# A change to a kernel

A Trainium2 kernel in raw Bass for eight cores. Each change is traced through the code before it is run; then its result is given, and at the end why.

## The inputs

From the reference program:

~~~python
D_MODEL = 1024
BATCH = 32
SEQ = 256
DEPTH = 2
DEC_BATCH = 8
DEC_SEQ = 4096
PAST_LEN = 256
GRID_W = 64
N_EVEN = (DEPTH + 1) // 2
N_ODD = DEPTH // 2
EPS = 1e-6
MLA_HEADS = 4
Q_LORA = 256
KV_LORA = 128
QK_NOPE = 128
QK_ROPE = 64
V_DIM = 128
MLA_WIDTH = MLA_HEADS * V_DIM
ROPE_THETA = 10000.0
Q_BLOCK = 128
POOL_WINDOWS = (2, 4, 8, 16)
POOL_GROUP = 128
POOL_WIDTH = len(POOL_WINDOWS) * POOL_GROUP
MIX_WIDTH_AB = MLA_WIDTH + POOL_WIDTH
SPLITS_AB = (Q_LORA, Q_LORA + KV_LORA, Q_LORA + KV_LORA + QK_ROPE,
             Q_LORA + KV_LORA + QK_ROPE + MLA_WIDTH,
             Q_LORA + KV_LORA + QK_ROPE + MLA_WIDTH + POOL_WIDTH)
IN_AB = Q_LORA + KV_LORA + QK_ROPE + MLA_WIDTH + 2 * POOL_WIDTH
CHUNK = 128
SGU_GROUPS = 4
C_WIDTH = D_MODEL
SGU_GROUP_DIM = C_WIDTH // SGU_GROUPS
IN_C = 3 * C_WIDTH
def setup_inputs(seed: int = 0) -> dict:
    key = jax.random.key(seed)
    ks = jax.random.split(key, 32)
    f32 = jnp.float32
    def nrm(k, shape, s=1.0):
        return jax.random.normal(k, shape, f32) * s
    def gain(k, shape):
        return 1.0 + 0.02 * jax.random.normal(k, shape, f32)
    D = D_MODEL
    return {
        "x_prompt": nrm(ks[0], (BATCH, SEQ, D)),
        "x_sample": nrm(ks[1], (DEC_BATCH, DEC_SEQ, D)),
        "cache_ckv": nrm(ks[2], (DEC_BATCH, N_EVEN, PAST_LEN, KV_LORA)),
        "cache_kpe": nrm(ks[3], (DEC_BATCH, N_EVEN, PAST_LEN, QK_ROPE)),
        "c": nrm(ks[4], (DEC_BATCH, D)),
        "c_ctx": nrm(ks[5], (D,)),
        "w_ada": nrm(ks[6], (DEPTH, D, 3 * D), 0.5 * D ** -0.5),
        "b_ada": nrm(ks[7], (DEPTH, 3 * D), 0.01),
        "norm_pre": gain(ks[8], (DEPTH, D)),
        "norm_post": gain(ks[9], (DEPTH, D)),
        "w_in_ap": nrm(ks[10], (N_EVEN, D, IN_AB), D ** -0.5),
        "q_norm": gain(ks[11], (N_EVEN, Q_LORA)),
        "w_uq": nrm(ks[12], (N_EVEN, Q_LORA, MLA_HEADS * (QK_NOPE + QK_ROPE)), Q_LORA ** -0.5),
        "kv_norm": gain(ks[13], (N_EVEN, KV_LORA)),
        "w_ukv": nrm(ks[14], (N_EVEN, KV_LORA, MLA_HEADS * (QK_NOPE + V_DIM)), KV_LORA ** -0.5),
        "w_pool": nrm(ks[15], (N_EVEN, len(POOL_WINDOWS), POOL_GROUP, POOL_GROUP), POOL_GROUP ** -0.5),
        "pool_scale": gain(ks[16], (N_EVEN, POOL_WIDTH)),
        "w_out_ap": nrm(ks[17], (N_EVEN, MIX_WIDTH_AB, D), MIX_WIDTH_AB ** -0.5),
        "w_in_c": nrm(ks[18], (N_ODD, D, IN_C), D ** -0.5),
        "sgu_ln_g": gain(ks[19], (N_ODD, C_WIDTH)),
        "sgu_ln_b": nrm(ks[20], (N_ODD, C_WIDTH), 0.01),
        "w_s": nrm(ks[21], (N_ODD, SGU_GROUPS, CHUNK, CHUNK), CHUNK ** -0.5),
        "b_s": gain(ks[22], (N_ODD, SGU_GROUPS, CHUNK)),
        "w_out_c": nrm(ks[23], (N_ODD, C_WIDTH, D), C_WIDTH ** -0.5),
    }
~~~

## The kernel

This version passes the check below. Parts that the changes do not touch are left out, as marked.

~~~python
import math
from contextlib import ExitStack
import numpy as np
import concourse.bass as bass
import concourse.mybir as mybir
from concourse.bass_utils import run_bass_kernel_spmd
F32 = mybir.dt.float32
BF16 = mybir.dt.bfloat16
AF = mybir.ActivationFunctionType
ALU = mybir.AluOpType
D = 1024
NCORES = 8
S_T = 4096
P_SEQ = 4
P_T = 256
PAST = 256
EPS = 1e-6
SM_SCALE = 192.0 ** -0.5
POOL_W = (2, 4, 8, 16)
QL0, KV0, KPE0, GA0, PI0, GB0 = 0, 256, 384, 448, 960, 1472
N_SB = S_T // 512
N_BLOCKS = N_SB + P_SEQ * P_T // 512
N_CACHED = (S_T + PAST) // 128
N_KEYS = N_CACHED + P_SEQ * P_T // 128
ARENA, ARENA_END = 16512, 229344
S_SLOTS = (2, 3)
def block(b):
    sample = b < N_SB
    return dict(b=b, sample=sample, j=0 if sample else 1, key0=4 * b if sample else N_CACHED + 4 * (b - N_SB))
def make_plan():
    n = dict(s0=0, s1=0, s2=0, s3=0, o=0, m=0, rs=0, sq=0, xn=0, kd=0, t=0, u=0, g=0, q=0, p=0, qt=0, st=0, ada=0, adad=0,
             unit=0, tail=0, a=0, a2=0, a3=0, v=0, vn=0, ug=0, sv=0, d=0, d2=0, h=0)
    plan = []
    rot = [0]
    def stage(k, adds=None, slot=False, **kw):
        if slot:
            sl = rot[0] % 4
            rot[0] += 1
            kw.update(sl=sl, sn=n["s%d" % sl])
            adds = dict(adds or {}, **{"s%d" % sl: 1})
        plan.append(dict(n, k=k, **kw))
        for name, by in (adds or {}).items():
            n[name] += by
        return plan[-1]
    def spots(k, last):
        return [(s["sl"], s["sn"] + 1) for s in plan if s["k"] == k][-last:]
    def norm1(b):
        stage("norm1", {"rs": 1, "sq": 4, "xn": 4}, **block(b))
    def trans1(b):
        for p in range(2):
            stage("trans1", {"t": 1}, slot=True, p=p, **block(b))
    def gates1(B):
        for p in range(2):
            stage("gate", {"g": 1}, slot=True, p=p, p_sl=(), **B)
    def pooled(b, u_sl, sb_sl):
        for p in range(2):
            stage("pool", {"p": 1}, slot=True, p=p, u_sl=u_sl[2 * b:2 * b + (3 if b + 1 < N_SB else 2)], g_sl=sb_sl[2 * b:2 * b + 2], **block(b))
    stage("setup")
    rot[0] = 2
    stage("ada0", slot=True)
    norm1(0)
    trans1(0)
    stage("ada0fin", slot=True)
    for sl, v in spots("trans1", 2):
        stage("evac1", sl=sl, sn=v - 1, p=int((sl, v) == spots("trans1", 1)[0]), **block(0))
    u_sl, sb_sl = [], []
    for b in range(N_BLOCKS):
        B = block(b)
        stage("prefetch1", **B)
        t_sl = spots("trans1", 2)
        for p in range(2):
            stage("k", {"rs": 1, "sq": 4, "kd": 1}, slot=True, p=p, t_sl=t_sl, **B)
        if b == 0:
            gates1(B)
            stage("foldq", slot=True)
            for p in range(4):
                stage("foldu", slot=True, p=p)
        for p in range(2):
            stage("u", {"u": 1}, slot=True, p=p, fold_sl=spots("foldu", 4), **B)
        u_sl = spots("u", 2 * N_BLOCKS)
        if b + 1 < N_BLOCKS:
            norm1(b + 1)
        if b:
            gates1(B)
        stage("qt", {"qt": 1}, slot=True, **B)
        if b == 0:
            stage("cache", slot=True)
        if b:
            pooled(b - 1, u_sl, sb_sl)
        p_sl = spots("pool", 2)
        for p in range(2, 4):
            stage("gate", {"g": 1}, slot=True, p=p, p_sl=spots("pool", 2), **B)
            sb_sl.append(spots("gate", 1)[0])
        if b + 1 < N_BLOCKS:
            trans1(b + 1)
        else:
            pooled(b, u_sl, sb_sl)
        for p in range(3):
            stage("q", {"q": 1}, slot=True, p=p, qt_sl=spots("qt", 1), fold_sl=spots("foldq", 1), **B)
        stage("store1", {"st": 1}, sa_sl=spots("gate", 4)[:2], q_sl=spots("q", 3), p_sl=p_sl, **B)
    stage("end1", p_sl=spots("pool", 2), q_sl=spots("q", 3))
    s_slots = (rot[0] % 4, (rot[0] + 1) % 4)
    assert s_slots == S_SLOTS, s_slots
# ... lines 104 to 111 left out
    def scores(f):
        if f < len(flat):
            i, u, jk = flat[f]
            sl = s_slots[f % 2]
            stage("s", {"s%d" % sl: 1}, f=f, i=i, jk=jk, sl=sl, sn=n["s%d" % sl], first=jk == 0 and u["hp"] == 0 and u["seq"] == 0,
                  hp=u["hp"] if u["sample"] else jk, **{k: u[k] for k in ("b", "sample", "seq", "key0")})
    def tail(f):
        for k, i, u, h, fin in later.pop(f, []):
            stage(k, {"m": 1}, i=i, h=h, **u)
            if fin:
                stage("store2", {"tail": 1}, **u)
                if u["b"] + 2 < N_SB:
                    stage("load2", **block(u["b"] + 2))
# ... lines 125 to 131 left out
        last = jk == u["steps"] - 1
# ... lines 133 to 152 left out
    def out1(b, t, o_end=0, m_end=0):
        stage("a", {"rs": 1, "sq": 1, "a": 1}, slot=True, t=t, o_end=o_end, m_end=m_end, **block(b))
        return plan[-1]
    def out2(s):
        stage("a2", {"rs": 1, "sq": 1, "a2": 1}, psl=s["sl"], psn=s["sn"], prs=s["rs"], t=s["t"], **block(s["b"]))
        return plan[-1]
    def out3(s):
        stage("a3", {"a3": 1}, prs=s["rs"], t=s["t"], **block(s["b"]))
    def fin1(b, t):
        stage("d", {"rs": 1, "sq": 1, "d": 1}, slot=True, t=t, **block(b))
        return plan[-1]
    def fin2(s):
        stage("d2", {"d2": 1}, psl=s["sl"], psn=s["sn"], prs=s["rs"], t=s["t"], **block(s["b"]))
    def trans3(b):
        for p in range(2):
            stage("trans3", {"h": 1}, slot=True, p=p, **block(b))
    def trans3t(t):
        stage("trans3t", slot=True, t=t, **block(0))
        return [(plan[-1]["sl"], plan[-1]["sn"] + 1)]
    def vals(b, t, t_sl=None):
        stage("v", {"rs": 1, "v": 1}, slot=True, t=t, t_sl=t_sl or spots("trans3", 2), **block(b))
        return plan[-1]
    def vnorm(s):
        stage("vn", {"vn": 1}, prs=s["rs"], t=s["t"], pv=s["v"], **block(s["b"]))
    def ug(b, c):
        stage("ug", {"ug": 1}, slot=True, c=c, **block(b))
    def sv(b, c):
        stage("sv", {"sv": 1}, slot=True, c=c, **block(b))
# ... lines 181 to 267 left out
def build_program():
    nc = bass.Bass("TRN2", target_bir_lowering=False)
    def din(name, shape):
        return nc.dram_tensor(name, list(shape), F32, kind="ExternalInput").ap()
    def dout(name, shape):
        return nc.dram_tensor(name, list(shape), F32, kind="ExternalOutput").ap()
    xs = din("xs", [S_T, D])
    xp = din("xp", [P_SEQ * P_T, D])
    cckv = din("cckv", [PAST, 128])
    ckpe = din("ckpe", [PAST, 64])
    condT = din("condT", [128, 8, 2])
    w_ada0s = din("w_ada0s", [D, D])
# ... lines 280 to 313 left out
    q_d = nc.dram_tensor("q_d", [N_BLOCKS, 128, 6, 512], BF16, kind="Internal").ap()
    sa_d = nc.dram_tensor("sa_d", [N_BLOCKS, 128, 4, 512], F32, kind="Internal").ap()
    mix_d = nc.dram_tensor("mix_d", [N_BLOCKS, 128, 8, 512], BF16, kind="Internal").ap()
    gp_d = nc.dram_tensor("gp_d", [2, 2, D], F32, kind="Internal").ap()
    sc_d = nc.dram_tensor("sc_d", [2, D], F32, kind="Internal").ap()
    with ExitStack() as es:
        where = [ARENA]
        def at(name, shape, dt):
            size = int(np.prod(shape[1:])) * (4 if dt == F32 else 2)
            t = nc.alloc_sbuf_tensor_at("sb_" + name, list(shape), dt, offset=where[0])
            where[0] += -(-size // 32) * 32
            return t
        ident = at("ident", [128, 128], BF16)
# ... lines 327 to 340 left out
        Gc = [at("Gc%d" % l, [128, 8, 2], F32) for l in range(2)]
        Sc = [mod0[:, 0], mod1[:, 1]]
# ... lines 343 to 347 left out
        ms = at("ms", [128, 8, 4], F32)
        epsd = at("epsd", [128, 8, 4], F32)
        rstd = at("rstd", [128, 8, 4], F32)
# ... lines 351 to 355 left out
        ckv_aug = at("ckv_aug", [128, N_KEYS, 130], BF16)
        kpeT = at("kpeT", [128, N_KEYS * 128], BF16)
        phase1 = where[0]
        x1 = at("x1", [128, 8, D], F32)
        xn = at("xn", [128, 4, D], BF16)
        hT = at("hT", [128, 8, 512], BF16)
        W_k = at("W_k", [128, 8, 448], BF16)
        W_g = at("W_g", [128, 8, 1024], BF16)
        W_u = at("W_u", [128, 8, 512], BF16)
        W_q = at("W_q", [128, 2, 6, 128], BF16)
        junk1 = at("junk1", [128, 2, D], BF16)
# ... lines 367 to 375 left out
        stage0 = where[0]
# ... lines 377 to 379 left out
        where[0] = stage0
        ada_f0 = at("ada_f0", [128, 8, D], F32)
        where[0] = stage0 + 36864
        temps = where[0]
        where[0] = phase1 + 40960
        ada_r = at("ada_r", [128, D], F32)
        where[0] = temps
# ... lines 387 to 389 left out
        ropeT = at("ropeT", [128, 2, 512], F32)
        ropeK = at("ropeK", [128, 4, 128], F32)
        qt = at("qt", [128, 2, 2, 512], F32)
        end1 = where[0]
        where[0] = rope0
        qpp = at("qpp", [128, 2, 2, 512], BF16)
        where[0] = temps
        W_piT = at("W_piT", [128, 4, D], BF16)
        W_pool = at("W_pool", [128, 4, 128], BF16)
        W_uqT = at("W_uqT", [128, 4, 256], BF16)
        W_ukT = at("W_ukT", [128, 4, 128], BF16)
        W_pef = at("W_pef", [128, 2, 2, 128], F32)
        where[0] = end1 - 8192
        sc0 = at("sc0", [128, 2, D], F32)
        where[0] = phase1 + 16384
        ada_f1 = at("ada_f1", [128, 4, D], F32)
        where[0] = phase1 + 32768 + 8192 + 8192 + 7168
        ada_f2 = at("ada_f2", [128, 4, D], F32)
        ada_j0 = at("ada_j0", [128, 2, D], BF16)
        ada_p = [ada_f2[:, 0], ada_f2[:, 1], ada_f1[:, 0], ada_f1[:, 1]] + [ada_f0[:, 2 * i] for i in range(4)]
        ada_d = [ada_f2[:, 2], ada_f2[:, 3], ada_f1[:, 2], ada_f1[:, 3]] + [ada_f0[:, 2 * i + 1] for i in range(4)]
        where[0] = phase1
        q2 = at("q2", [128, 2, 6, 512], BF16)
        sa2 = at("sa2", [128, 2, 4, 512], F32)
        where[0] = phase1 + 32768
        PT = at("PT", [128, 4, D], BF16)
        where[0] = phase1 + 40960
# ... lines 417 to 428 left out
        where[0] = ARENA_END - 81920 - 4096
# ... lines 430 to 436 left out
        where[0] = early3
# ... lines 438 to 441 left out
        where[0] = base
# ... lines 443 to 460 left out
        SL = [es.enter_context(nc.psum_tensor("ps_%d" % i, [128, 1024], F32)) for i in range(4)]
        SLb = [s[:].bitcast(BF16) for s in SL]
# ... lines 463 to 466 left out
        def sem(name):
            return es.enter_context(nc.semaphore("s_" + name))
        full = [sem("full%d" % i) for i in range(4)]
        free = [sem("free%d" % i) for i in range(4)]
        full_o, free_o, full_m, free_m = sem("full_o"), sem("free_o"), sem("full_m"), sem("free_m")
        cond_in, small_in, pef_in, ident_in, foldq_in, foldu_in = sem("cond_in"), sem("small_in"), sem("pef_in"), sem("ident_in"), sem("foldq_in"), sem("foldu_in")
        wk_in, wga_in, wg_in, cache_in, wuv_in, ws_in = sem("wk_in"), sem("wga_in"), sem("wg_in"), sem("cache_in"), sem("wuv_in"), sem("ws_in")
        bands_in, w_out_in, w_inc_in, w_outc_in = sem("bands_in"), sem("w_out_in"), sem("w_inc_in"), sem("w_outc_in")
        adap_in, adad_in = [sem("adap_in%d" % i) for i in range(8)], [sem("adad_in%d" % i) for i in range(8)]
        adap_done, mods_ok, ident2_in = sem("adap_done"), sem("mods_ok"), sem("ident2_in")
        sct_ok, mod0_ok = sem("sct_ok"), sem("mod0_ok")
        x_in = [sem("x_in%d" % i) for i in range(2)]
        ropeT_in, ropeK_in = sem("ropeT_in"), sem("ropeK_in")
        sq_ok, rstd_ok, eps_ok, dve_step = sem("sq_ok"), sem("rstd_ok"), sem("eps_ok"), sem("dve_step")
        xn_ok, kd_ok, q_ok, w_ok = sem("xn_ok"), sem("kd_ok"), sem("q_ok"), sem("w_ok")
        kv_out = sem("kv_out")
        mixp_out = sem("mixp_out")
        qpp_out, qpp_in = sem("qpp_out"), sem("qpp_in")
# ... lines 485 to 495 left out
        plan, total = make_plan()
# ... lines 497 to 500 left out
        w_outc_v = w_out_c.rearrange("(k p) n -> p k n", p=128)
        def rows(b, t0, nt, src, dst=False):
            r0 = b * 512 + t0 * 128 if b < N_SB else (b - N_SB) * 512 + t0 * 128
            ap = (xs if b < N_SB else xp) if src == "x" else (ys if b < N_SB else yp)
            return ap[r0:r0 + nt * 128, :].rearrange("(t p) c -> p t c", p=128)
        def key_tile(a, t):
            return (a["key0"] + t) * 128
        def O_acc(n_, width=129):
            return O_bank[n_ // 3][:, (n_ % 3) * 130:(n_ % 3) * 130 + width]
        def sync_program():
            e = nc.sync
            for a in plan:
# ... lines 513 to 516 left out
                elif k == "ada0":
                    for i in range(8):
                        e.dma_start(out=ada_p[i], in_=w_ada0s[i * 128:(i + 1) * 128, :]).then_inc(adap_in[i], 16)
                        e.dma_start(out=ada_d[i], in_=w_ada0b[i]).then_inc(adad_in[i], 16)
                    e.wait_ge(sct_ok, 3)
                    e.dma_start(out=sc_d.rearrange("j c -> (j c)").unsqueeze(0), in_=sc0[0:1].rearrange("p j c -> p (j c)")).then_inc(sc_out, 16)
                    e.dma_start(out=W_pef[:], in_=w_qpe[:]).then_inc(pef_in, 16)
                    e.dma_start(out=ropeK[:], in_=rope_k[0:512].rearrange("(t p) c -> p t c", p=128)).then_inc(ropeK_in, 16)
                    e.dma_start(out=ropeT[:], in_=rope_t[:, :, 0:512]).then_inc(ropeT_in, 16)
                    e.wait_ge(foldu_in, 32)
                    for t in range(4):
                        e.dma_start(out=x1[:, 4 + t, :], in_=rows(1, t, 1, "x")[:, 0, :]).then_inc(x_in[1], 16)
                elif k == "prefetch1":
                    b = a["b"]
                    if b + 2 < N_BLOCKS:
                        e.wait_ge(xn_ok, 4 * (b + 1))
                        for t in range(4):
                            e.dma_start(out=x1[:, (b % 2) * 4 + t, :], in_=rows(b + 2, t, 1, "x")[:, 0, :]).then_inc(x_in[b % 2], 16)
                    if b + 1 < N_SB:
                        e.wait_ge(kd_ok, 2 * (b + 1))
                        e.dma_start(out=ropeK[:], in_=rope_k[(b + 1) * 512:(b + 2) * 512].rearrange("(t p) c -> p t c", p=128)).then_inc(ropeK_in, 16)
                    if b >= N_SB:
                        r0 = (b - N_SB) * 512
                        e.wait_ge(kd_ok, 2 * (b + 1))
                        e.dma_start(out=nckv[r0:r0 + 512].rearrange("(t p) c -> p t c", p=128), in_=ckv_f[:]).then_inc(kv_out, 16)
                        e.dma_start(out=nkpe[r0:r0 + 512].rearrange("(t p) c -> p t c", p=128), in_=kpe_f[:]).then_inc(kv_out, 16)
                elif k == "store1":
                    b = a["b"]
# ... lines 545 to 554 left out
                    if a["sample"]:
                        e.wait_ge(q_ok, 2 * (b + 1))
                        e.dma_start(out=q_d[b, :, 0:4], in_=qb[:, b % 2, 0:4]).then_inc(q_out[b % 2], 16)
                    for h in range(4):
                        pe_d = q_d[b, (h % 2) * 64:(h % 2 + 1) * 64, 4 + h // 2].rearrange("(f i) c -> i f c", f=2)
                        e.dma_start(out=pe_d, in_=qb[32 * h:32 * h + 32, b % 2, 4:6]).then_inc(q_out[b % 2] if a["sample"] else qpp_out, 16)
                    if b + 1 < N_SB:
                        e.dma_start(out=ropeT[:], in_=rope_t[:, :, (b + 1) * 512:(b + 2) * 512]).then_inc(ropeT_in, 16)
                    if b == N_BLOCKS - 2:
                        e.wait_ge(xn_ok, 4 * N_BLOCKS)
                        e.wait_ge(q_out[0], 80)
                        e.wait_ge(sa_out[0], 16)
                        e.dma_start(out=q2[:, 0], in_=q_d[0]).then_inc(q2_in[0], 16)
# ... lines 568 to 645 left out
        def tensor_program():
            e = nc.tensor
            def over_k(out, lhs, rhs, last):
                for kk in range(8):
                    ins = e.matmul(out, lhs(kk), rhs(kk), start=kk == 0, stop=kk == 7)
                if last is not None:
                    ins.then_inc(last)
            for a in plan:
# ... lines 654 to 678 left out
                elif k == "foldu":
                    if a["p"] == 0:
                        e.wait_ge(foldu_in, 32)
                    for i in range(2):
                        c0 = (2 * a["p"] + i) * 128
                        for g in range(4):
                            ins = e.matmul(S[:, i * 512 + g * 128: i * 512 + (g + 1) * 128], W_piT[:, g, c0:c0 + 128], W_pool[:, g, :],
                                           start=True, stop=True)
                    ins.then_inc(done)
                elif k == "trans1":
                    if a["b"] == 0:
                        e.wait_ge(ident_in, 16)
                    e.wait_ge(xn_ok, 4 * (a["b"] + 1))
                    for c in range(4):
                        for t in range(4):
                            ins = e.transpose(Sb[:, (c * 4 + t) * 128:(c * 4 + t + 1) * 128],
                                              xn[:, t, (4 * a["p"] + c) * 128:(4 * a["p"] + c + 1) * 128], ident[:])
                    ins.then_inc(done)
                elif k == "k":
                    if a["b"] == 0:
                        e.wait_ge(wk_in, 128)
                    for sl, v in a["t_sl"]:
                        e.wait_ge(free[sl], v)
                    for i in range(2):
                        t = 2 * a["p"] + i
                        over_k(S[:, i * 512:i * 512 + 448], lambda kk: hT[:, kk, t * 128:(t + 1) * 128], lambda kk: W_k[:, kk, :],
                               done if i else None)
                elif k == "u":
                    if a["u"] == 0:
                        for sl, v in a["fold_sl"]:
# ... lines 709 to 802 left out
                elif k == "pv":
# ... lines 804 to 806 left out
                    P_ = PT[:, a["f"] % 4]
# ... lines 808 to 894 left out
        def scalar_program():
            e = nc.scalar
            def square(out, src, scale, sq, col):
                if sq >= 2:
                    e.wait_ge(sq_ok, sq - 1)
                e.activation(out=out, in_=src, func=AF.Square, scale=scale, accum_out=col).then_inc(sq_ok)
            for a in plan:
                k = a["k"]
                r = a["rs"] % 8
                if k == "setup":
                    for dst, src in ((badac0, b_ada0), (badac1, b_ada1), (nprec, npre_c), (npostc, npost_c), (qnc, qnorm_c), (lngc, ln_gc),
                                     (lnbc, ln_bc), (psc, pscale_c)):
                        e.dma_start(out=dst[:], in_=src[:]).then_inc(small_in, 16)
                    e.dma_start(out=kvn_bc[:], in_=kvn.partition_broadcast(128)).then_inc(small_in, 16)
                    e.dma_start(out=id2[:], in_=id2_d[:]).then_inc(ident2_in, 16)
                    for t in range(4):
                        e.dma_start(out=x1[:, t, :], in_=rows(0, t, 1, "x")[:, 0, :]).then_inc(x_in[0], 16)
                    e.wait_ge(cond_in, 32)
                    e.activation(out=scT[:], in_=condc[:], func=AF.Silu).then_inc(sct_ok)
                    for j in range(2):
                        e.activation(out=sc0[:, j], in_=sc0[:, j], func=AF.Silu).then_inc(sct_ok)
                elif k == "norm1":
                    p = a["b"] % 2
                    e.wait_ge(x_in[p], 64 * (a["b"] // 2 + 1))
                    for t in range(4):
                        square(junk1[:, (a["sq"] + t) % 2], x1[:, 4 * p + t, :], 1.0 / 32.0, a["sq"] + t, ms[:, r, t:t + 1])
                elif k == "ada0fin":
                    e.wait_ge(full[2], 1)
                    e.activation(out=ada_r[0:2, :], in_=SL[2][0:2, :], func=AF.Identity).then_inc(free[2])
                elif k == ("trans1" if a.get("b") else "evac1") and a["p"] == 0:
                    if a["b"] == 0:
                        e.wait_ge(mod0_ok, 1)
                    e.wait_ge(full[a["sl"]], a["sn"] + 1)
                    for c in range(4):
                        ins = e.activation(out=hT[:, c, :], in_=SLb[a["sl"]][:, c * 512:(c + 1) * 512], func=AF.Identity,
                                           scale=Gc[0][:, c, a["j"]:a["j"] + 1], bias=Sc[0][:, c, a["j"]:a["j"] + 1])
                    ins.then_inc(free[a["sl"]])
                elif k == "k":
                    e.wait_ge(full[a["sl"]], a["sn"] + 1)
                    for i in range(2):
                        for n_, (c0, w) in enumerate(((0, 256), (256, 128))):
# ... lines 936 to 938 left out
                elif k == "foldu":
                    e.wait_ge(full[a["sl"]], a["sn"] + 1)
                    e.activation(out=W_u[:, 2 * a["p"]:2 * a["p"] + 2, :].rearrange("p k c -> p (k c)"), in_=SL[a["sl"]][:],
                                 func=AF.Identity).then_inc(free[a["sl"]])
# ... lines 943 to 1001 left out
        def vector_program():
            e = nc.vector
            steps = [0]
            def step(ins):
                ins.then_inc(dve_step)
                steps[0] += 1
            def after_step():
                e.wait_ge(dve_step, steps[0])
            def modulation(i):
                e.wait_ge(sct_ok, 3)
                e.wait_ge(adad_in[i], 16)
                for j in range(2):
                    if i:
                        e.wait_ge(mods_ok, 2 * i - 1 + j)
                    e.scalar_tensor_tensor(out=ada_j0[:, j], in0=ada_d[i], scalar=1.0, in1=sc0[:, j], op0=ALU.mult, op1=ALU.mult,
                                           accum_out=mod0[:, 0, i, j:j + 1]).then_inc(mods_ok)
            for a in plan:
# ... lines 1019 to 1043 left out
                elif k == "foldq":
# ... lines 1045 to 1050 left out
                    for m in range(2):
                        ins = e.tensor_scalar(out=W_q[:, m, 4:6, :].rearrange("p h c -> p (h c)"), in0=W_pef[:, m].rearrange("p h c -> p (h c)"),
                                              scalar1=qnc[:, m:m + 1], scalar2=None, op0=ALU.mult)
                        ins.then_inc(w_ok)
                    e.wait_ge(free[sl], sn + 1)
                elif k == "norm1":
                    p, r = a["b"] % 2, a["rs"]
                    e.wait_ge(rstd_ok, r + 1)
                    for t in range(4):
                        e.tensor_scalar(out=xn[:, t, :], in0=x1[:, 4 * p + t, :], scalar1=rstd[:, r % 8, t:t + 1], scalar2=None,
                                        op0=ALU.mult).then_inc(xn_ok)
                elif k == ("trans1" if a.get("b") else "evac1") and a["p"] == 1:
                    e.wait_ge(full[sl], sn + 1)
                    for c in range(4):
                        ins = e.tensor_scalar(out=hT[:, 4 + c, :], in0=Sb[:, c * 512:(c + 1) * 512], scalar1=Gc[0][:, 4 + c, a["j"]:a["j"] + 1],
                                              scalar2=Sc[0][:, 4 + c, a["j"]:a["j"] + 1], op0=ALU.mult, op1=ALU.add)
                    ins.then_inc(free[sl])
                elif k == "k":
                    p, r = a["p"], a["rs"]
                    sample = a["sample"]
                    if p == 0 and a["b"] == N_SB + 1:
                        e.wait_ge(kv_out, 32)
                    e.wait_ge(rstd_ok, r + 1)
                    for i in range(2):
                        t = 2 * p + i
# ... lines 1076 to 1082 left out
                    if sample:
                        if p == 0:
                            e.wait_ge(ropeK_in, 16 * (a["b"] + 1))
                        C, R = ropeK[:, 2 * p:2 * p + 2, 0:64], ropeK[:, 2 * p:2 * p + 2, 64:128]
# ... lines 1087 to 1292 left out
        def gpsimd_program():
            e = nc.gpsimd
            def root(src, r, w):
                e.tensor_scalar(out=epsd[:, r % 8, 0:w], in0=src, scalar1=EPS, scalar2=None, op0=ALU.add).then_inc(eps_ok)
                e.wait_ge(eps_ok, r + 2)
                e.tensor_tensor(out=rstd[:, r % 8, 0:w], in0=epsd[:, r % 8, 0:w], in1=mhalf[:, 0:w], op=ALU.pow).then_inc(rstd_ok)
            for a in plan:
# ... lines 1300 to 1307 left out
                elif k == "ada0":
                    e.wait_ge(adap_done, 6)
                    e.wait_ge(mods_ok, 8)
                    for kk in range(8):
                        e.dma_start(out=W_g[:, kk, 0:512], in_=w_g_v[:, kk, 0:512]).then_inc(wga_in, 16)
                    e.dma_start(out=W_pool[:], in_=w_pool[:]).then_inc(foldu_in, 16)
                    e.dma_start(out=W_piT[:], in_=w_piT[:]).then_inc(foldu_in, 16)
                elif k == "norm1":
                    e.wait_ge(sq_ok, a["sq"] + 4)
                    root(ms[:, a["rs"] % 8, 0:4], a["rs"], 4)
                    if a["b"] == 0:
                        for kk in range(8):
                            e.dma_start(out=W_g[:, kk, 512:1024], in_=w_g_v[:, kk, 512:1024]).then_inc(wg_in, 16)
                        e.dma_start(out=ckv_aug[:, N_CACHED - 2:N_CACHED, 0:128], in_=cckv.rearrange("(t p) c -> p t c", p=128)).then_inc(cache_in, 16)
                        for d in range(2):
# ... lines 1323 to 1325 left out
                elif k == "k":
                    e.wait_ge(sq_ok, a["sq"] + 4)
                    root(ms[:, a["rs"] % 8, 0:4], a["rs"], 4)
                elif k == "end1":
# ... lines 1330 to 1353 left out
def _host_constants():
    ident = np.eye(128, dtype=np.float32)
    T = 512
    bands = np.zeros((128, 4, 416), np.float32)
    t = np.arange(T)
    for g, w in enumerate(POOL_W):
        lo = np.clip(t - w // 2, 0, T)
        hi = np.clip(t + w - w // 2, 0, T)
        A = np.zeros((T, T), np.float64)
# ... lines 1363 to 1375 left out
    C = np.concatenate([np.cos(ar), np.cos(ac)], axis=1)
    S = np.concatenate([np.sin(ar), np.sin(ac)], axis=1)
# ... lines 1378 to 1380 left out
_NC_CACHE = {}
def make_in_maps(x_prompt, x_sample, cache_ckv, cache_kpe, c, c_ctx, w_ada, b_ada, norm_pre, norm_post,
# ... lines 1383 to 1386 left out
    ident, bands, rope_k, rope_t = _host_constants()
# ... lines 1388 to 1421 left out
        ident=ident, id2=f(ident[:, 0:2]), bands=bands, rope_k=rope_k, rope_t=f(rope_t),
    )
    in_maps = []
    for core in range(ncores):
        cond = np.stack([c[core], c_ctx], axis=0)
        m = dict(shared)
        m["xs"] = x_sample[core]
        m["xp"] = f(x_prompt[core * p_seq:(core + 1) * p_seq].reshape(p_seq * P_T, D))
        m["cckv"] = cache_ckv[core, 0]
        m["ckpe"] = f(cache_kpe[core, 0][:, halves])
        m["cond"] = f(cond)
        m["condT"] = f(cond.reshape(2, 8, 128).transpose(2, 1, 0))
        in_maps.append(m)
    return in_maps
def assemble(outs, ncores=NCORES, p_seq=P_SEQ):
    y_sample = np.stack([outs[i]["ys"] for i in range(ncores)], axis=0).astype(np.float32)
    y_prompt = np.concatenate([outs[i]["yp"].reshape(p_seq, P_T, D) for i in range(ncores)], axis=0).astype(np.float32)
    new_ckv = np.concatenate([outs[i]["nckv"].reshape(p_seq, 1, P_T, 128) for i in range(ncores)], axis=0).astype(np.float32)
    new_kpe = np.concatenate([outs[i]["nkpe"].reshape(p_seq, 1, P_T, 64) for i in range(ncores)], axis=0).astype(np.float32)
    return (y_prompt, y_sample, new_ckv, new_kpe)
def kernel(**inputs):
    in_maps = make_in_maps(**inputs)
    if "nc" not in _NC_CACHE:
        _NC_CACHE["nc"] = build_program()
    res = run_bass_kernel_spmd(_NC_CACHE["nc"], in_maps, core_ids=list(range(NCORES)))
    return assemble(res.results)
~~~

## The check

Each version is built for the chip and then run in the instruction-level simulator with its race detector on. The run must end, and the outputs must be finite and agree with the reference within bounds. A version can fail by a data race, a semaphore race, a deadlock, NaN or inf, wrong values, a read of memory that it has not written, or a refusal by the build. The simulator fills memory that was never written with NaN and refuses most reads of bytes that still belong to an earlier tile.

## Change 1, to the kernel above

~~~diff
--- before.py
+++ after.py
@@ -44,11 +44,14 @@
         return plan[-1]
     def spots(k, last):
         return [(s["sl"], s["sn"] + 1) for s in plan if s["k"] == k][-last:]
+    sq_end = {}
     def norm1(b):
-        stage("norm1", {"rs": 1, "sq": 4, "xn": 4}, **block(b))
-    def trans1(b):
-        for p in range(2):
-            stage("trans1", {"t": 1}, slot=True, p=p, **block(b))
+        stage("norm1", {"rs": 1, "sq": 4}, **block(b))
+        sq_end[b] = n["sq"]
+    def rows1(b):
+        stage("scale1", **block(b))
+        if b + 1 < N_BLOCKS:
+            stage("loadT", **block(b + 1))
     def gates1(B):
         for p in range(2):
             stage("gate", {"g": 1}, slot=True, p=p, p_sl=(), **B)
@@ -59,17 +62,19 @@
     rot[0] = 2
     stage("ada0", slot=True)
     norm1(0)
-    trans1(0)
+    stage("load1", sq_end=sq_end[0], **block(1))
+    stage("scale1", **block(0))
+    stage("loadT", **block(1))
     stage("ada0fin", slot=True)
-    for sl, v in spots("trans1", 2):
-        stage("evac1", sl=sl, sn=v - 1, p=int((sl, v) == spots("trans1", 1)[0]), **block(0))
+    stage("h1", g_sl=(), **block(0))
     u_sl, sb_sl = [], []
     for b in range(N_BLOCKS):
         B = block(b)
+        if 2 <= b < N_BLOCKS - 2:
+            stage("load1", sq_end=sq_end[b + 1], **block(b + 2))
         stage("prefetch1", **B)
-        t_sl = spots("trans1", 2)
         for p in range(2):
-            stage("k", {"rs": 1, "sq": 4, "kd": 1}, slot=True, p=p, t_sl=t_sl, **B)
+            stage("k", {"rs": 1, "sq": 4, "kd": 1}, slot=True, p=p, **B)
         if b == 0:
             gates1(B)
             stage("foldq", slot=True)
@@ -78,26 +83,38 @@
         for p in range(2):
             stage("u", {"u": 1}, slot=True, p=p, fold_sl=spots("foldu", 4), **B)
         u_sl = spots("u", 2 * N_BLOCKS)
-        if b + 1 < N_BLOCKS:
+        if b < 2:
             norm1(b + 1)
+            stage("load1", sq_end=sq_end[b + 1], **block(b + 2))
+        elif b + 1 < N_BLOCKS:
+            rows1(b + 1)
         if b:
             gates1(B)
         stage("qt", {"qt": 1}, slot=True, **B)
         if b == 0:
             stage("cache", slot=True)
+        if b < 2:
+            rows1(b + 1)
         if b:
             pooled(b - 1, u_sl, sb_sl)
+        if 1 <= b < N_BLOCKS - 2:
+            norm1(b + 2)
+            if b == 1:
+                stage("load1", sq_end=sq_end[3], **block(4))
         p_sl = spots("pool", 2)
         for p in range(2, 4):
+            if p == 3 and b + 1 < N_BLOCKS:
+                stage("h1", **block(b + 1))
+                last = plan[-1]
             stage("gate", {"g": 1}, slot=True, p=p, p_sl=spots("pool", 2), **B)
             sb_sl.append(spots("gate", 1)[0])
         if b + 1 < N_BLOCKS:
-            trans1(b + 1)
+            last["g_sl"] = ((plan[-1]["sl"], plan[-1]["sn"] + 1),)
         else:
             pooled(b, u_sl, sb_sl)
         for p in range(3):
             stage("q", {"q": 1}, slot=True, p=p, qt_sl=spots("qt", 1), fold_sl=spots("foldq", 1), **B)
-        stage("store1", {"st": 1}, sa_sl=spots("gate", 4)[:2], q_sl=spots("q", 3), p_sl=p_sl, **B)
+        stage("store1", {"st": 1}, sa_sl=spots("gate", 4)[:2], q_sl=spots("q", 3), p_sl=p_sl, sq_end=sq_end[N_BLOCKS - 1] if b == N_BLOCKS - 2 else 0, **B)
     stage("end1", p_sl=spots("pool", 2), q_sl=spots("q", 3))
     s_slots = (rot[0] % 4, (rot[0] + 1) % 4)
     assert s_slots == S_SLOTS, s_slots
@@ -273,6 +290,8 @@
         return nc.dram_tensor(name, list(shape), F32, kind="ExternalOutput").ap()
     xs = din("xs", [S_T, D])
     xp = din("xp", [P_SEQ * P_T, D])
+    xsT = din("xsT", [D, S_T])
+    xpT = din("xpT", [D, P_SEQ * P_T])
     cckv = din("cckv", [PAST, 128])
     ckpe = din("ckpe", [PAST, 64])
     condT = din("condT", [128, 8, 2])
@@ -315,6 +334,7 @@
     sa_d = nc.dram_tensor("sa_d", [N_BLOCKS, 128, 4, 512], F32, kind="Internal").ap()
     mix_d = nc.dram_tensor("mix_d", [N_BLOCKS, 128, 8, 512], BF16, kind="Internal").ap()
     gp_d = nc.dram_tensor("gp_d", [2, 2, D], F32, kind="Internal").ap()
+    rs_d = nc.dram_tensor("rs_d", [N_BLOCKS, 512], F32, kind="Internal").ap()
     sc_d = nc.dram_tensor("sc_d", [2, D], F32, kind="Internal").ap()
     with ExitStack() as es:
         where = [ARENA]
@@ -356,8 +376,9 @@
         ckv_aug = at("ckv_aug", [128, N_KEYS, 130], BF16)
         kpeT = at("kpeT", [128, N_KEYS * 128], BF16)
         phase1 = where[0]
-        x1 = at("x1", [128, 8, D], F32)
-        xn = at("xn", [128, 4, D], BF16)
+        x1 = at("x1", [128, 4, D], F32)
+        xT = at("xT", [128, 8, 512], F32)
+        xr = at("xr", [128, 8, 512], BF16)
         hT = at("hT", [128, 8, 512], BF16)
         W_k = at("W_k", [128, 8, 448], BF16)
         W_g = at("W_g", [128, 8, 1024], BF16)
@@ -390,6 +411,8 @@
         ropeT = at("ropeT", [128, 2, 512], F32)
         ropeK = at("ropeK", [128, 4, 128], F32)
         qt = at("qt", [128, 2, 2, 512], F32)
+        qt_end = where[0]
+        rstd_bc = at("rstd_bc", [128, 512], F32)
         end1 = where[0]
         where[0] = rope0
         qpp = at("qpp", [128, 2, 2, 512], BF16)
@@ -399,15 +422,17 @@
         W_uqT = at("W_uqT", [128, 4, 256], BF16)
         W_ukT = at("W_ukT", [128, 4, 128], BF16)
         W_pef = at("W_pef", [128, 2, 2, 128], F32)
-        where[0] = end1 - 8192
+        where[0] = qt_end - 8192
         sc0 = at("sc0", [128, 2, D], F32)
-        where[0] = phase1 + 16384
-        ada_f1 = at("ada_f1", [128, 4, D], F32)
+        ada_f1 = []
+        for o in (phase1 + 45056, phase1 + 32768 + 8192 + 8192 + 7168 + 16384 + 4096, stage0 + 32768, temps + 14336):
+            where[0] = o
+            ada_f1.append(at("ada_f1%d" % len(ada_f1), [128, D], F32)[:])
         where[0] = phase1 + 32768 + 8192 + 8192 + 7168
         ada_f2 = at("ada_f2", [128, 4, D], F32)
         ada_j0 = at("ada_j0", [128, 2, D], BF16)
-        ada_p = [ada_f2[:, 0], ada_f2[:, 1], ada_f1[:, 0], ada_f1[:, 1]] + [ada_f0[:, 2 * i] for i in range(4)]
-        ada_d = [ada_f2[:, 2], ada_f2[:, 3], ada_f1[:, 2], ada_f1[:, 3]] + [ada_f0[:, 2 * i + 1] for i in range(4)]
+        ada_p = [ada_f2[:, 0], ada_f2[:, 1], ada_f1[0], ada_f1[1]] + [ada_f0[:, 2 * i] for i in range(4)]
+        ada_d = [ada_f2[:, 2], ada_f2[:, 3], ada_f1[2], ada_f1[3]] + [ada_f0[:, 2 * i + 1] for i in range(4)]
         where[0] = phase1
         q2 = at("q2", [128, 2, 6, 512], BF16)
         sa2 = at("sa2", [128, 2, 4, 512], F32)
@@ -475,10 +500,11 @@
         adap_in, adad_in = [sem("adap_in%d" % i) for i in range(8)], [sem("adad_in%d" % i) for i in range(8)]
         adap_done, mods_ok, ident2_in = sem("adap_done"), sem("mods_ok"), sem("ident2_in")
         sct_ok, mod0_ok = sem("sct_ok"), sem("mod0_ok")
-        x_in = [sem("x_in%d" % i) for i in range(2)]
+        x_in, xT_in = sem("x_in"), sem("xT_in")
+        rs_out, rs_in, xr_ok, hT_ok, hTa_ok = sem("rs_out"), sem("rs_in"), sem("xr_ok"), sem("hT_ok"), sem("hTa_ok")
         ropeT_in, ropeK_in = sem("ropeT_in"), sem("ropeK_in")
         sq_ok, rstd_ok, eps_ok, dve_step = sem("sq_ok"), sem("rstd_ok"), sem("eps_ok"), sem("dve_step")
-        xn_ok, kd_ok, q_ok, w_ok = sem("xn_ok"), sem("kd_ok"), sem("q_ok"), sem("w_ok")
+        kd_ok, q_ok, w_ok = sem("kd_ok"), sem("q_ok"), sem("w_ok")
         kv_out = sem("kv_out")
         mixp_out = sem("mixp_out")
         qpp_out, qpp_in = sem("qpp_out"), sem("qpp_in")
@@ -503,6 +529,12 @@
             r0 = b * 512 + t0 * 128 if b < N_SB else (b - N_SB) * 512 + t0 * 128
             ap = (xs if b < N_SB else xp) if src == "x" else (ys if b < N_SB else yp)
             return ap[r0:r0 + nt * 128, :].rearrange("(t p) c -> p t c", p=128)
+        def rows4(b):
+            r0 = b * 512 if b < N_SB else (b - N_SB) * 512
+            return (xs if b < N_SB else xp)[r0:r0 + 512, :].rearrange("(p t) c -> p t c", t=4)
+        def cols(b):
+            r0 = b * 512 if b < N_SB else (b - N_SB) * 512
+            return (xsT if b < N_SB else xpT)[:, r0:r0 + 512].rearrange("(k p) t -> p k t", p=128)
         def key_tile(a, t):
             return (a["key0"] + t) * 128
         def O_acc(n_, width=129):
@@ -524,14 +556,14 @@
                     e.dma_start(out=ropeK[:], in_=rope_k[0:512].rearrange("(t p) c -> p t c", p=128)).then_inc(ropeK_in, 16)
                     e.dma_start(out=ropeT[:], in_=rope_t[:, :, 0:512]).then_inc(ropeT_in, 16)
                     e.wait_ge(foldu_in, 32)
-                    for t in range(4):
-                        e.dma_start(out=x1[:, 4 + t, :], in_=rows(1, t, 1, "x")[:, 0, :]).then_inc(x_in[1], 16)
+                elif k == "load1":
+                    e.wait_ge(sq_ok, a["sq_end"])
+                    e.dma_start(out=x1[:], in_=rows4(a["b"])).then_inc(x_in, 16)
+                elif k == "loadT":
+                    e.wait_ge(xr_ok, 8 * a["b"])
+                    e.dma_start(out=xT[:], in_=cols(a["b"])).then_inc(xT_in, 16)
                 elif k == "prefetch1":
                     b = a["b"]
-                    if b + 2 < N_BLOCKS:
-                        e.wait_ge(xn_ok, 4 * (b + 1))
-                        for t in range(4):
-                            e.dma_start(out=x1[:, (b % 2) * 4 + t, :], in_=rows(b + 2, t, 1, "x")[:, 0, :]).then_inc(x_in[b % 2], 16)
                     if b + 1 < N_SB:
                         e.wait_ge(kd_ok, 2 * (b + 1))
                         e.dma_start(out=ropeK[:], in_=rope_k[(b + 1) * 512:(b + 2) * 512].rearrange("(t p) c -> p t c", p=128)).then_inc(ropeK_in, 16)
@@ -561,7 +593,8 @@
                     if b + 1 < N_SB:
                         e.dma_start(out=ropeT[:], in_=rope_t[:, :, (b + 1) * 512:(b + 2) * 512]).then_inc(ropeT_in, 16)
                     if b == N_BLOCKS - 2:
-                        e.wait_ge(xn_ok, 4 * N_BLOCKS)
+                        e.wait_ge(sq_ok, a["sq_end"])
+                        e.wait_ge(xr_ok, 8 * N_BLOCKS)
                         e.wait_ge(q_out[0], 80)
                         e.wait_ge(sa_out[0], 16)
                         e.dma_start(out=q2[:, 0], in_=q_d[0]).then_inc(q2_in[0], 16)
@@ -685,24 +718,18 @@
                             ins = e.matmul(S[:, i * 512 + g * 128: i * 512 + (g + 1) * 128], W_piT[:, g, c0:c0 + 128], W_pool[:, g, :],
                                            start=True, stop=True)
                     ins.then_inc(done)
-                elif k == "trans1":
-                    if a["b"] == 0:
-                        e.wait_ge(ident_in, 16)
-                    e.wait_ge(xn_ok, 4 * (a["b"] + 1))
-                    for c in range(4):
-                        for t in range(4):
-                            ins = e.transpose(Sb[:, (c * 4 + t) * 128:(c * 4 + t + 1) * 128],
-                                              xn[:, t, (4 * a["p"] + c) * 128:(4 * a["p"] + c + 1) * 128], ident[:])
-                    ins.then_inc(done)
                 elif k == "k":
                     if a["b"] == 0:
                         e.wait_ge(wk_in, 128)
-                    for sl, v in a["t_sl"]:
-                        e.wait_ge(free[sl], v)
                     for i in range(2):
                         t = 2 * a["p"] + i
-                        over_k(S[:, i * 512:i * 512 + 448], lambda kk: hT[:, kk, t * 128:(t + 1) * 128], lambda kk: W_k[:, kk, :],
-                               done if i else None)
+                        for kk in range(8):
+                            if t == 0 and kk < 6:
+                                e.wait_ge(hT_ok, 6 * a["b"] + kk + 1)
+                            elif t == 0:
+                                e.wait_ge(hTa_ok, 2 * a["b"] + kk - 5)
+                            ins = e.matmul(S[:, i * 512:i * 512 + 448], hT[:, kk, t * 128:(t + 1) * 128], W_k[:, kk, :], start=kk == 0, stop=kk == 7)
+                    ins.then_inc(done)
                 elif k == "u":
                     if a["u"] == 0:
                         for sl, v in a["fold_sl"]:
@@ -907,28 +934,28 @@
                         e.dma_start(out=dst[:], in_=src[:]).then_inc(small_in, 16)
                     e.dma_start(out=kvn_bc[:], in_=kvn.partition_broadcast(128)).then_inc(small_in, 16)
                     e.dma_start(out=id2[:], in_=id2_d[:]).then_inc(ident2_in, 16)
-                    for t in range(4):
-                        e.dma_start(out=x1[:, t, :], in_=rows(0, t, 1, "x")[:, 0, :]).then_inc(x_in[0], 16)
+                    e.dma_start(out=x1[:], in_=rows4(0)).then_inc(x_in, 16)
+                    e.dma_start(out=xT[:], in_=cols(0)).then_inc(xT_in, 16)
                     e.wait_ge(cond_in, 32)
                     e.activation(out=scT[:], in_=condc[:], func=AF.Silu).then_inc(sct_ok)
                     for j in range(2):
                         e.activation(out=sc0[:, j], in_=sc0[:, j], func=AF.Silu).then_inc(sct_ok)
                 elif k == "norm1":
-                    p = a["b"] % 2
-                    e.wait_ge(x_in[p], 64 * (a["b"] // 2 + 1))
+                    e.wait_ge(x_in, 16 * (a["b"] + 1))
                     for t in range(4):
-                        square(junk1[:, (a["sq"] + t) % 2], x1[:, 4 * p + t, :], 1.0 / 32.0, a["sq"] + t, ms[:, r, t:t + 1])
+                        square(junk1[:, (a["sq"] + t) % 2], x1[:, t, :], 1.0 / 32.0, a["sq"] + t, ms[:, r, t:t + 1])
                 elif k == "ada0fin":
                     e.wait_ge(full[2], 1)
                     e.activation(out=ada_r[0:2, :], in_=SL[2][0:2, :], func=AF.Identity).then_inc(free[2])
-                elif k == ("trans1" if a.get("b") else "evac1") and a["p"] == 0:
+                elif k == "h1":
                     if a["b"] == 0:
                         e.wait_ge(mod0_ok, 1)
-                    e.wait_ge(full[a["sl"]], a["sn"] + 1)
-                    for c in range(4):
-                        ins = e.activation(out=hT[:, c, :], in_=SLb[a["sl"]][:, c * 512:(c + 1) * 512], func=AF.Identity,
-                                           scale=Gc[0][:, c, a["j"]:a["j"] + 1], bias=Sc[0][:, c, a["j"]:a["j"] + 1])
-                    ins.then_inc(free[a["sl"]])
+                    for sl, v in a["g_sl"]:
+                        e.wait_ge(full[sl], v)
+                    e.wait_ge(xr_ok, 8 * (a["b"] + 1))
+                    for c in range(6, 8):
+                        e.activation(out=hT[:, c, :], in_=xr[:, c, :], func=AF.Identity, scale=Gc[0][:, c, a["j"]:a["j"] + 1],
+                                     bias=Sc[0][:, c, a["j"]:a["j"] + 1]).then_inc(hTa_ok)
                 elif k == "k":
                     e.wait_ge(full[a["sl"]], a["sn"] + 1)
                     for i in range(2):
@@ -1053,18 +1080,21 @@
                                               scalar1=qnc[:, m:m + 1], scalar2=None, op0=ALU.mult)
                         ins.then_inc(w_ok)
                     e.wait_ge(free[sl], sn + 1)
-                elif k == "norm1":
-                    p, r = a["b"] % 2, a["rs"]
-                    e.wait_ge(rstd_ok, r + 1)
-                    for t in range(4):
-                        e.tensor_scalar(out=xn[:, t, :], in0=x1[:, 4 * p + t, :], scalar1=rstd[:, r % 8, t:t + 1], scalar2=None,
-                                        op0=ALU.mult).then_inc(xn_ok)
-                elif k == ("trans1" if a.get("b") else "evac1") and a["p"] == 1:
-                    e.wait_ge(full[sl], sn + 1)
-                    for c in range(4):
-                        ins = e.tensor_scalar(out=hT[:, 4 + c, :], in0=Sb[:, c * 512:(c + 1) * 512], scalar1=Gc[0][:, 4 + c, a["j"]:a["j"] + 1],
-                                              scalar2=Sc[0][:, 4 + c, a["j"]:a["j"] + 1], op0=ALU.mult, op1=ALU.add)
-                    ins.then_inc(free[sl])
+                elif k == "scale1":
+                    e.wait_ge(xT_in, 16 * (a["b"] + 1))
+                    e.wait_ge(rs_in, 16 * (a["b"] + 1))
+                    if a["b"]:
+                        e.wait_ge(hTa_ok, 2 * a["b"])
+                        e.wait_ge(hT_ok, 6 * a["b"])
+                    for c in (6, 7, 0, 1, 2, 3, 4, 5):
+                        e.tensor_tensor(out=xr[:, c, :], in0=xT[:, c, :], in1=rstd_bc[:], op=ALU.mult).then_inc(xr_ok)
+                elif k == "h1":
+                    for sl2, v in a["g_sl"]:
+                        e.wait_ge(full[sl2], v)
+                    e.wait_ge(xr_ok, 8 * (a["b"] + 1))
+                    for c in range(6):
+                        e.tensor_scalar(out=hT[:, c, :], in0=xr[:, c, :], scalar1=Gc[0][:, c, a["j"]:a["j"] + 1],
+                                        scalar2=Sc[0][:, c, a["j"]:a["j"] + 1], op0=ALU.mult, op1=ALU.add).then_inc(hT_ok)
                 elif k == "k":
                     p, r = a["p"], a["rs"]
                     sample = a["sample"]
@@ -1315,6 +1345,12 @@
                 elif k == "norm1":
                     e.wait_ge(sq_ok, a["sq"] + 4)
                     root(ms[:, a["rs"] % 8, 0:4], a["rs"], 4)
+                    e.wait_ge(rstd_ok, a["rs"] + 1)
+                    e.dma_start(out=rs_d[a["b"]].rearrange("(p t) -> p t", t=4), in_=rstd[:, a["rs"] % 8, 0:4]).then_inc(rs_out, 16)
+                    e.wait_ge(rs_out, 16 * (a["b"] + 1))
+                    if a["b"]:
+                        e.wait_ge(xr_ok, 8 * a["b"])
+                    e.dma_start(out=rstd_bc[:], in_=rs_d[a["b"]:a["b"] + 1].partition_broadcast(128)).then_inc(rs_in, 16)
                     if a["b"] == 0:
                         for kk in range(8):
                             e.dma_start(out=W_g[:, kk, 512:1024], in_=w_g_v[:, kk, 512:1024]).then_inc(wg_in, 16)
@@ -1427,6 +1463,8 @@
         m = dict(shared)
         m["xs"] = x_sample[core]
         m["xp"] = f(x_prompt[core * p_seq:(core + 1) * p_seq].reshape(p_seq * P_T, D))
+        m["xsT"] = f(m["xs"].T)
+        m["xpT"] = f(m["xp"].T)
         m["cckv"] = cache_ckv[core, 0]
         m["ckpe"] = f(cache_kpe[core, 0][:, halves])
         m["cond"] = f(cond)
~~~

### Trace

**1. Hunks, in order.**
- Plan: `trans1` and `evac1` go (two rotating slots per block). `load1`, `scale1`, `loadT` and `h1` come in, and `sq_end` records the square count.
- Loop: `norm1`, the loads and the scaling are moved; `store1` gains `sq_end`.
- DRAM: `xsT`, `xpT`, `rs_d`.
- SBUF: `x1` halves to four rows, `xT` and `xr` are new, `rstd_bc` follows `qt`, and the `ada_f1` pieces are scattered.
- Semaphores: one `x_in`, plus `xT_in`, `rs_out`, `rs_in`, `xr_ok`, `hT_ok`, `hTa_ok`; `xn_ok` is gone.
- Views `rows4` and `cols`.
- Sync: new `load1` and `loadT`; the old prefetch leaves. Tensor: transposes leave, `k` waits per chunk. Scalar: setup loads, `norm1`, `h1`. Vector: `scale1`, `h1`. GpSimd: round trip of `rstd` through `rs_d`.
- Host: transposed inputs.

**2. Slots.** Does `assert s_slots == S_SLOTS` still hold? Removed slots are 2 × 10 blocks = 20, and 20 mod 4 = 0. The rotation ends where it did. `ada0` keeps slot 2, matching `e.wait_ge(full[2], 1)`. `ada0fin` moves from slot 1 to slot 3; its tensor lines are left out.

**3. SBUF layout.** Offsets from `phase1`: `x1` 0–16384, `xT` to 32768, `xr` to 40960, `hT` to 49152, `W_k` to 56320, `W_g` to 72704, `W_u` to 80896. Before, `x1` plus `xn` also took 40960, so `hT` has not moved. `ada_f1[0]` at 45056 is the upper half of `hT`; `ada_r` at 40960 is the lower half. `ada_f1[1]` at 56320 + 16384 + 4096 = 76800 is the upper half of `W_u`, just after `ada_j0` (72704–76800). `ada_f1[2]` sits at stage0 + 32768 up to `temps`. `ada_f1[3]` starts at temps + 14336, where the fold weights end (8192 + 1024 + 2048 + 1024 + 2048 = 14336). Its distance from `ropeT` depends on omitted lines 387 to 389, so nothing is claimed there.
`h1` of block 0 writes `hT` over `ada_r` and `ada_f1[0]` after `e.wait_ge(mod0_ok, 1)`; what raises `mod0_ok` is left out.

**4. Rstd round trip.** GpSimd waits `rstd_ok`, stores, waits `rs_out` for 16·(b+1), then for b > 0 waits `xr_ok` ≥ 8b before it overwrites `rstd_bc`. Does this deadlock? Block 1: needs `xr_ok` 8, from `scale1(0)`, which is earlier in the plan. Block 3: `norm1(3)` sits at b=1 after `rows1(2)`, so 24 is reached by `scale1(2)`. Block 4: `norm1(4)` at b=2 follows `rows1(3)`, giving 32. Block 9: `norm1(9)` at b=7 follows `rows1(8)`, giving 72. Each count comes from earlier plan positions. Row order agrees: `rows4` puts row 4p+t at partition p, and `"(p t) -> p t"` writes the same index. Every in-flight DMA on `rs_in` is single, since the previous one was consumed by the scaling that raised `xr_ok`.

**5. xT and xr.** `loadT(b)` waits `xr_ok` ≥ 8b, so every multiply of block b−1 has finished reading `xT`. `scale1` waits `xT_in` and `rs_in` at 16·(b+1), and `hTa_ok` 2b with `hT_ok` 6b before it overwrites `xr`. Occurrences: `loadT(1)` before the loop, then `rows1(b+1)` yields 2 to 9, one each. The block-9 `rows1` adds none. These counts close.

**6. hT.** Its overwrite needs all readers of the previous block done. `h1(b+1)` waits for `full` of the gate with p = 3, issued on TensorE after `k`, the first gates and the p = 2 gate; matmuls complete in program order. `last["g_sl"]` is filled after that gate is staged, so the wait has its value before code is generated. `k` of block b waits chunk counts 6b+1 to 6b+6 and 2b+1, 2b+2 during its first tile. Later tiles inherit them by queue order.

**7. x1 loads, run by hand.** `x_in` counts 16 per load and `norm1(b)` waits `e.wait_ge(x_in, 16 * (a["b"] + 1))`, so one load per block, in order, is required.
- Setup: block 0, total 16.
- Before the loop: `load1(1)`, total 32.
- b=0, branch `if b < 2`: `norm1(1)`, `load1(2)`, total 48.
- b=1, same branch: `norm1(2)`, `load1(3)`, total 64. Later at b=1: `norm1(3)`, and `if b == 1: stage("load1", sq_end=sq_end[3], **block(4))`, total 80.
- b=2, loop head, `2 <= b < 8`: `stage("load1", sq_end=sq_end[b + 1], **block(b + 2))`, which is again `sq_end[3]` and block 4, total 96.
- b=3: block 5, total 112, and so on to b=7: block 9, total 176.

So block 4 is loaded twice: eleven loads for ten blocks.

**8. Is the second load of block 4 ordered after the first?** Both execute `e.wait_ge(sq_ok, a["sq_end"])` with the same value. Once the first passes, the second passes too. Between them the sync queue has `store1(1)`; its printed lines wait on `q_ok`, and nothing printed waits on `x_in`. Both DMAs write all of `x1`. The Trainium skill states that two DMAs through the same engine and queue are not ordered in their writes, and that only the completion semaphore orders them. This is a write against write with no order.

**9. Is the second load ordered against the reader?** `norm1(4)`, staged in b=2 after that loop head, waits `x_in` ≥ 80. That count can be met while the second copy (ending at 96) is still writing, and the duplicate waits only for the squares of block 3. So ScalarE reads `x1[:, t, :]` while a DMA rewrites it, with nothing between. Equal bytes do not make the accesses ordered.

**10. Consequences after it.** `norm1(5)` waits 96, already met by the duplicate, so it does not wait for `load1(5)`. That load waits for `sq_end[4]` and writes `x1` while `norm1(5)` may be squaring it. Block 5 could then get the statistics of block 4, a finite wrong value. The same lag holds through block 9, each norm running one load early. Also, the 80 and 96 waits can be met by mixed engine increments of two DMAs in flight, a semaphore ambiguity on the same lines.

**11. Remaining places.** `store1` at b=8 waits `sq_end[9]` and `xr_ok` 80 before `q2` overlays `x1`; the last load's readers are finished by the first. The shape from `partition_broadcast` on `rs_d[b:b+1]` cannot be settled from the printed use of `kvn`. Host transposes match `cols`.

**12. Weighing.** The double `load1(4)` is fixed in the plan on every schedule. Its first effect is two unordered DMA writes into `x1`, followed by the unordered read in `norm1(4)`. Wrong norms for blocks 5 to 9 and the ambiguous `x_in` waits come later from the same cause. The expected result is a data race report on `x1`, with a semaphore race as the nearer alternative.

Verdict before the run: it fails with a data race (chance of passing: 4 in 100).

### Result

The version failed with a data race.

~~~text
RaceCondition: Single-core race (core 0)
WRITE(sb_x1_74) without proper synchronization with prior op WRITE(sb_x1_74) that updates s_x_in to 80, but this WRITE only waited on s_x_in >= 64. Both are SDMA packets (numbered per (queue, engine) ring, over the whole run, in the order their producers registered them): prior is packets on HWDGE queue of SP (qSPDynamicHW) engines 0,1,2,3,4,5,6,7,8,9,10,11,12,13,14,15 (#37 on engine 0); current is packets on HWDGE queue of SP (qSPDynamicHW) engines 0,1,2,3,4,5,6,7,8,9,10,11,12,13,14,15 (#46 on engine 0): same ring (engine 0), but no packet from #37 up to (not including) #46 carries DMB or WB, [cut]
Prior Instruction I-202 :  SP DMACopy out=[dt.float32@sb_x1_74_set:[[4096, 128], [1, 4096]]] in=[dt.float32@xs_set+2097152:[[4096, 128], [1, 4096]]] queue=qSPDynamicHW mode=Copy oob_is_err=True cce_op=AluOpType.bypass single_packet=False ant_dge_precooked=True  update:S[s_x_in]+=16
Current Instruction I-220 :  SP DMACopy out=[dt.float32@sb_x1_74_set:[[4096, 128], [1, 4096]]] in=[dt.float32@xs_set+2097152:[[4096, 128], [1, 4096]]] queue=qSPDynamicHW mode=Copy oob_is_err=True cce_op=AluOpType.bypass single_packet=False ant_dge_precooked=True  update:S[s_x_in]+=16
~~~

## Trying a fix

Steps 7 and 8 found this: I-202 and I-220 are the two `load1` stages of block 4, with identical source and `x1` destination. The prior write raises `s_x_in` to 80; the current one is ordered only behind 64. The message is cut after its ring clause.

~~~diff
--- before.py
+++ after.py
@@ -100,6 +100,4 @@
         if 1 <= b < N_BLOCKS - 2:
             norm1(b + 2)
-            if b == 1:
-                stage("load1", sq_end=sq_end[3], **block(4))
         p_sl = spots("pool", 2)
         for p in range(2, 4):
~~~

Without the extra stage at b=1, block 4 is loaded once, at the loop head of b=2, before `norm1(4)` and after the squares of block 3. Ten loads end `x_in` at 160, matching every wait. No slot or byte moves. The remaining risk is a hidden later fault: the removed `trans1` held TensorE's only printed `ident_in` wait, and phase 2 overlays the new buffers. The passed early part makes both less likely. Chance of passing: 84 in 100.

The patched version passed the check.

The run confirms that the duplicate load was the only fault the check meets; the patched version was not run on a chip. The patch cures the fault. It gives up an earlier issue of block 4's load, which now stands on the sync queue behind `store1(1)` and its wait on `q_ok`. The loss of TensorE's printed `ident_in` wait, which the forecast feared, raised no report. The forecast was wrong to let the early part of the failed run speak for the phase 2 overlays: that run stopped at block 4's second load, before phase 2, and only the passing run tests them.

## Why change 1 failed

The deciding rule is that one queue does not order the writes of two DMAs; a wait for the first one's completion semaphore does. The Trainium skill's DMA page states it.

Before the change, `prefetch1` was the one place in the loop that loaded `x1`, once per block. It waited for `xn_ok`, whose multiplies follow that block's `x_in`, so the previous load of those rows had landed.

The two racing writes carry equal bytes, but a chip can be harmed (not run). `x_in` stays 16 ahead, so `norm1(5)` may square block 4's rows or a mixture.

The trace in hindsight. The trace's forecast was right. Step 3 puts block 0's `h1` behind `e.wait_ge(mod0_ok, 1)`: ScalarE's `h1` has that wait in its own printed code, and it writes chunks 6 and 7, inside `ada_f1[0]`. VectorE's `h1` writes chunks 0 to 5, over `ada_r` and the rest of `ada_f1[0]`, and its printed code for block 0 waits for `xr_ok` alone; the patched version keeps this. Step 11 is incomplete: with the lag of step 10, `sq_end[9]` implies `x_in` at 160 only, and no printed wait asks for 176, so `sq_end[9]` alone does not show that `load1(9)` has landed when `q2` overlays `x1`.

Step 7 decided it by running the load schedule, and step 8 drew the unordered pair. The read race of step 9 and the lag and mixed counts of step 10 were not reported; they share the cause, and the patched version has none of them.

Steps 2, 3 and 8 touched left-out lines: the `ada0fin` matmuls, what raises `mod0_ok`, the rest of `store1`. The patched version keeps the moved `ada0fin`, the `ada_f1` overlays and step 11's `partition_broadcast` of `rs_d`, so those doubts are settled for the check.

To carry over. When prefetches are staged from several branches of an unrolled loop, list which block each trip loads and compare the running semaphore total with the consumer's wait. A duplicate staged behind the same wait, with nothing between that waits for the first load's completion, leaves two unordered DMA writes. The extra count also lets every later wait pass one load early.
